# A change to a kernel

A Trainium2 kernel in Tile. Each change is traced through the code before it is run; then its result is given, and at the end why.

## The inputs

From the reference program:

~~~python
D_MODEL = 2048
BATCH = 1
SEQ = 512
DEPTH = 1
CHUNK = 64
PLE_DIM = 256
EPS = 1e-6
A_HEADS = 8
A_HEAD_DIM = 128
A_WIDTH = A_HEADS * A_HEAD_DIM
IDX_HEADS = 16
IDX_DIM = 64
TOPK_MAX = 256
R_HEADS = 8
R_KEY_DIM = 128
R_VAL_DIM = 128
R_WIDTH = R_HEADS * R_VAL_DIM
ROPE_BASE = 10000.0
N_BUCKETS = 32
MAX_DISTANCE = 128
SPLITS = (A_WIDTH, A_WIDTH, A_WIDTH, A_WIDTH,
          IDX_HEADS * IDX_DIM, IDX_DIM, IDX_HEADS,
          R_HEADS * R_KEY_DIM, R_HEADS * R_KEY_DIM,
          R_WIDTH, R_WIDTH,
          D_MODEL, D_MODEL)
IN_WIDTH = int(sum(SPLITS))
SPLIT_POINTS = tuple(int(s) for s in np.cumsum(SPLITS)[:-1])
kernel_name = 'hybrid_dsa_retention_gated_block'
_drawn_inputs = setup_inputs
def setup_inputs(seed: int = 0) -> dict:
    key = jax.random.key(seed)
    ks = jax.random.split(key, 14)
    f32 = jnp.float32
    x = jax.random.normal(ks[0], (BATCH, SEQ, D_MODEL), f32)
    p = jax.random.normal(ks[1], (DEPTH, BATCH, SEQ, PLE_DIM), f32)
    offsets = jax.random.randint(ks[2], (BATCH, 1), 0, 64) * CHUNK
    positions = (offsets + jnp.arange(SEQ)[None, :]).astype(jnp.int32)
    w_in = jax.random.normal(ks[3], (DEPTH, D_MODEL, IN_WIDTH), f32) * D_MODEL ** -0.5
    norm_gain = 1.0 + 0.02 * jax.random.normal(ks[4], (DEPTH, D_MODEL), f32)
    w_a_out = jax.random.normal(ks[5], (DEPTH, A_WIDTH, D_MODEL), f32) * A_WIDTH ** -0.5
    w_b_out = jax.random.normal(ks[6], (DEPTH, R_WIDTH, D_MODEL), f32) * R_WIDTH ** -0.5
    w_o = jax.random.normal(ks[7], (DEPTH, D_MODEL, D_MODEL), f32) * D_MODEL ** -0.5
    ret_gn_gain = 1.0 + 0.02 * jax.random.normal(ks[8], (DEPTH, R_WIDTH), f32)
    w_ple = jax.random.normal(ks[9], (DEPTH, PLE_DIM, D_MODEL), f32) * PLE_DIM ** -0.5
    w_ple_gate = jax.random.normal(ks[10], (DEPTH, D_MODEL, D_MODEL), f32) * D_MODEL ** -0.5
    rel_bias = 0.5 * jax.random.normal(ks[11], (N_BUCKETS, A_HEADS), f32)
    final_gain = 1.0 + 0.02 * jax.random.normal(ks[12], (D_MODEL,), f32)
    return {'x': x, 'p': p, 'positions': positions, 'w_in': w_in, 'norm_gain': norm_gain,
            'w_a_out': w_a_out, 'w_b_out': w_b_out, 'w_o': w_o, 'ret_gn_gain': ret_gn_gain,
            'w_ple': w_ple, 'w_ple_gate': w_ple_gate, 'rel_bias': rel_bias,
            'final_gain': final_gain}
def setup_inputs(seed=0):
    import zlib
    import numpy as np
    out = dict(_drawn_inputs(seed))
    spreads = {}
    factors = {'norm_gain': 4.383, 'ret_gn_gain': 8.0, 'rel_bias': 3.247, 'final_gain': 2.908}
    for name, (base, spread) in spreads.items():
        noise = np.random.default_rng([zlib.crc32(name.encode()), seed]).standard_normal(out[name].shape)
        drawn = base * np.exp(spread * noise) if base else spread * noise
        out[name] = __import__('jax').numpy.asarray(drawn.astype(out[name].dtype))
    for name, factor in factors.items():
        out[name] = (out[name] * factor).astype(out[name].dtype)
    return out
~~~

## The kernel

This version passes the check below. Parts that the changes do not touch are left out, as marked.

~~~python
import collections
import contextlib
import heapq
import math
import concourse.bass as bass
import concourse.tile as tile
from concourse import mybir
F32 = mybir.dt.float32
F32R = mybir.dt.float32r
BF = mybir.dt.bfloat16
F16 = mybir.dt.float16
I32 = mybir.dt.int32
AF = mybir.ActivationFunctionType
OP = mybir.AluOpType
L = 512
D = 2048
KT = D // 128
NH = 8
NT = L // 128
EPS = 1e-6
NEG = -1e30
TOFF = [0, 128, 384, 768]
JOFF = [0, 512, 1024]
IOFF = [0, 0, 256, 640]
TWO_PI_INV = 1.0 / (2.0 * math.pi)
ROUND = 12582912.0
PI_A, PI_B = 6.25, 0.03125
# ... lines 28 to 34 stand in the diff
    with contextlib.ExitStack() as ctx:
        cp = ctx.enter_context(tc.tile_pool(name="consts", bufs=1))
        up = ctx.enter_context(tc.tile_pool(name="slots", bufs=U_BUFS))
        bp = ctx.enter_context(tc.tile_pool(name="big", bufs=BIG_BUFS))
        wp = ctx.enter_context(tc.tile_pool(name="weights", bufs=W_BUFS))
        sm = ctx.enter_context(tc.tile_pool(name="small", bufs=8))
        pp = ctx.enter_context(tc.tile_pool(name="psum", bufs=8, space=bass.MemoryType.PSUM))
        dp = ctx.enter_context(tc.tile_pool(name="dram", bufs=1, space=bass.MemoryType.DRAM))
        if MANUAL:
            ctx.enter_context(tc.manual_schedule())
        def U(name, dt=F32):
            return up.tile([128, L], dt, name=name, tag="u")
        def B(name, dt=F32):
            return bp.tile([128, 1280], dt, name=name, tag="b")
        def P(name):
            return pp.tile([128, L], F32, name=name, tag="p")
        def S(name, n):
            return sm.tile([128, n], F32, name=name, tag=f"s{n}")
        def tok(t):
            return slice(128 * t, 128 * t + 128)
        raws = []
        units = []
        loaded = {}
        raw_tiles = {}
        unfinished = {}
        state = {"raw": 0, "split": 0, "rate": BG_RATE, "hold": False, "owed": False}
        in_raws, in_big, added = set(), set(), set()
        def raw(src, k0, nk, cols, plus=None):
            raws.append((src, k0, nk, cols, plus))
            return len(raws) - 1
        def block(src, chunks, cols=128):
            ids, k0 = [], 0
            for nk in chunks:
                ids.append(len(units))
                units.append((raw(src, k0, nk, cols), None, nk, cols))
                k0 += nk
            return ids
        def block_pair(s1, s2):
            b11, b12, b21, b22 = (s1, 0), (s2, 0), (s1, 8), (s2, 8)
            first = len(units)
# ... lines 75 to 78 left out
            return list(range(first, first + 7))
        def block_wide_pair(s1, s2):
            ks = range(0, 8, 2)
            t = [raw(s2, k, 2, 512, (s2, k + 8)) for k in ks]
            w11, w21, w22 = ([raw(s, k + o, 2, 512) for k in ks] for s, o in ((s1, 0), (s1, 8), (s2, 8)))
            s = [raw(s1, k, 2, 512, (s2, k)) for k in ks]
            in_big.update(t)
            first = len(units)
            for r, plus in ((t, (s1, 0)), (w11, None), (w21, None), (w22, None), (t, (s1, 8)), (t, None), (s, None)):
                units.extend((r[n], plus and (plus[0], plus[1] + k), 2, 512) for n, k in enumerate(ks))
            return [list(range(i, i + 4)) for i in range(first, first + 28, 4)]
        def view(t, nk, cols):
            return t.rearrange("p a c -> p (a c)")[:, 0:nk * cols].rearrange("p (a c) -> p a c", c=cols)
        def add_block(r, b):
            src, k0 = b
            _, _, nk, cols, _ = raws[r]
            pool.dma_start(out=view(raw_tiles[r], nk, cols), in_=src[:, k0:k0 + nk, :], accum_op=OP.add)
        def load_to(n):
            need = max((u[0] for u in units[:n]), default=-1) + 1
            while state["raw"] < need:
                i = state["raw"]
                src, k0, nk, cols, plus = raws[i]
                if nk * cols <= L and i < 4:
                    t = U("wraw4").rearrange("p (a c) -> p a c", c=128)
                elif i in in_big:
                    t = B("wt").rearrange("p (a c) -> p a c", c=128)
                else:
                    t = wp.tile([128, 8, 128], F32, name="wraw", tag="wraw", bufs=RAW_BUFS)
                sp.dma_start(view(t, nk, cols), src[:, k0:k0 + nk, :])
                raw_tiles[i] = t
                if plus is not None:
                    later(12 if i in in_big else 0, lambda i=i, plus=plus: add_block(i, plus))
                state["raw"] += 1
        def split_to(n, lag=1):
            while state["split"] < min(n, len(units)):
                i = state["split"]
                load_to(i + 1)
                r, plus, nk, cols = units[i]
                if r in unfinished:
                    unfinished[r]()
                raw = view(raw_tiles[r], nk, cols)
                if i in in_raws:
                    t = wp.tile([128, 2, 512], F32R, name="whl", tag="wraw", bufs=RAW_BUFS)
                    h, l = t[:, 0:1], t[:, 1:2]
                elif nk * cols == L:
                    h, l = (U(n, F32R).rearrange("p (a c) -> p a c", c=cols) for n in ("wh4", "wl4"))
                else:
                    h, l = (view(wp.tile([128, 8, 128], F32R, name=n, tag=n), nk, cols) for n in ("wh", "wl"))
                act.activation(h, raw, AF.Copy)
                def rest(r=r, plus=plus, l=l, raw=raw, h=h):
                    if unfinished.pop(r, None) is None:
                        return
                    dve.tensor_sub(l, raw, h.bitcast(F32))
                    if isinstance(plus, int):
                        dve.tensor_add(raw, raw, view(raw_tiles[plus], nk, cols))
                    elif plus is not None:
                        later(ADD_LAG if r in in_big and r not in added else 0, lambda: add_block(r, plus))
                        added.add(r)
                unfinished[r] = rest
                later(lag, rest)
                loaded[i] = (h, l)
                state["split"] += 1
        todo = collections.deque()
        bg = collections.deque()
        soon = []
        tick = [0, 0]
        def later(n, f):
            if n <= 0:
                return f()
            tick[1] += 1
            heapq.heappush(soon, (tick[0] + n, tick[1], f))
        def step():
            tick[0] += 1
            while soon and soon[0][0] <= tick[0]:
                heapq.heappop(soon)[2]()
# ... lines 154 to 160 stand in the diff
        def drain():
            while todo or soon:
                step()
        def ksteps(ids):
            return [(i, k) for i in ids for k in range(units[i][2])]
        def gemms(jobs, ahead=None, order=None, each=None):
            pss = [P(j[4]) for j in jobs]
            seqs = [ksteps(j[0]) for j in jobs]
            late = order is not None
            order = order or range(len(seqs[0]))
            for s in order:
                for ps, seq, (_, w, parts, c, _) in zip(pss, seqs, jobs):
                    i, k = seq[s]
                    if k == 0:
                        split_to(i + (ahead or AHEAD) - (late and s > 0))
                        load_to(i + AHEAD + LOADS)
                    h, l = loaded[i]
                    a, b = parts[s][0][:, c], parts[s][1][:, c]
                    o = ps[:w.stop - w.start, c]
                    pe.matmul(o, h[:, k, w], a, start=(s == order[0]), stop=False)
                    pe.matmul(o, h[:, k, w], b, start=False, stop=False)
                    pe.matmul(o, l[:, k, w], a, start=False, stop=(s == order[-1]))
                    step()
                if each is not None:
                    each(s)
            return pss
        ALL = slice(0, L)
        def gemm(ids, parts, name, c=ALL, order=None):
            return gemms([(ids, slice(0, 128), parts, c, name)], order=order)[0]
        LO, HI = slice(0, 256), slice(256, 512)
        PRODUCTS = ("s3", "a11", "a12", "s4", "s2", "a22", "s1")
        RUNS = [(n, part) for part, ns in enumerate(((0, 1), (0, 1), (2, 3), (2, 3, 4), (4, 5), (5, 6), (6,)))
# ... lines 193 to 196 left out
        def gemm_pair(ids, X, done, late=False):
            p, v, q, r = (P("ps_" + n) for n in ("p", "v", "q", "r"))
            E = {}
            def copy(n, src):
                E[n] = U(n)
                act.activation(E[n], src, AF.Copy)
# ... lines 203 to 206 left out
            def last():
# ... lines 208 to 224 left out
            for at, (n, part, ks) in enumerate(runs):
                at = max(at - 4, 0) if late else at
                i, o = ids[n], banks[n]
                if at in SPLIT_AT and not (late and at == 2):
                    split_to(ids[0] + SPLIT_AT[at], 5 if at == 2 else 1)
                if at in LOAD_AT:
                    load_to(ids[LOAD_AT.index(at)] + AHEAD + LOADS)
                w, c = loaded[i][part], (ALL, LO)[part]
                first = ended[n] == 0
                for k in ks:
                    ended[n] += 1
                    pe.matmul(o[:, c], w[:, k], X[PRODUCTS[n]][k][:, c], start=(n < 4 and first and k == 0),
                              stop=(ended[n] == 16), skip_group_check=True)
                    count += 1
                    if count % 2 == 0:
                        step()
                if ended[n] == 16 and n in after:
                    after[n]()
        def combos(lo, hi, name, keep=None):
            X = {n: [None] * 8 for n in PRODUCTS}
            T = {}
            def parts(n, k, src, sign=1.0):
                t = U(name + n, F32R)
                act.activation(t[:, LO], src, AF.Copy, scale=sign)
                if sign > 0:
                    dve.tensor_sub(t[:, HI], src, t[:, LO].bitcast(F32))
                else:
                    dve.scalar_tensor_tensor(t[:, HI], src, sign, t[:, LO].bitcast(F32), op0=OP.mult, op1=OP.subtract)
# ... lines 253 to 255 left out
                else:
                    later(6, lambda: sp.dma_start(dst, t.bitcast(F32)))
# ... lines 258 to 264 left out
            def one(k, i):
# ... lines 266 to 268 left out
                elif i == 1:
                    sums(k)
                    parts("s3", k, T[k][1][:, LO])
                elif i == 2:
                    parts("s1", k, T[k][0][:, LO])
                    parts("s2", k, T[k][0][:, HI])
                else:
                    parts("s4", k, T.pop(k)[1][:, HI])
                    parts("a22", k, hi(k)[:, HI])
            return X, one
        X_STEPS = 4
# ... lines 280 to 289 stand in the diff
            for n in (2 * h, 2 * h + 1):
                g, m = ((GB, 2 * n), (GA, 2 * n - 16))[n >= 8]
                u_g.append(block_pair(col(g, m), col(g, m + 1)))
        u_rz = [block_pair(col(RZ, m), col(RZ, m + 1)) for m in range(0, NH, 2)]
        u_qk = [block_pair(col(AQ, h), col(AK, h)) for h in range(NH)]
        u_az = [block_pair(col(AZ, h), col(AZ, h + 1)) for h in range(0, NH, 2)]
        u_wb = [block(w_b[m], (8,)) for m in range(16)]
        PAIRED = [m + 8 * i for m in range(8) for i in range(2)]
        u_wa = {m: block(w_a[m], (8,)) for m in PAIRED}
        u_d = [block_pair(w_o[m], w_o[m + 8]) for m in range(8)]
        u_p = [block(w_ple[:, 8 * q:8 * q + 8], (8,)) for q in range(MF // 4)]
        u_e = [block(w_gate[m], K8) for m in range(MF)]
        u_t = block(w_gt[0], (2,) * 3 + (1,) * 10, 512), block(w_pt[0], (1, 1), 512)
        in_raws.update(u_t[0][3:3 + IN_RAWS])
        g_sb = cp.tile([128, 40], F32, name="g_sb")
        act.dma_start(g_sb, gains)
# ... lines 306 to 312 stand in the diff
                sp.dma_start(t, xT[:, k, :])
                xs.append(t)
            elif k % 2 == 0:
                t = B("xk2")
                sp.dma_start(t[:, 0:1024].rearrange("p (a c) -> p a c", a=2), xT[:, k:k + 2, :])
                xs += [t[:, 0:512], t[:, 512:1024]]
        cs = cp.tile([128, 130], F32, name="cs")
        ident, invf, halfpi = cs[:, 0:128], cs[:, 128:129], cs[:, 129:130]
# ... lines 321 to 329 left out
        hparts = []
        acc = [None, None]
        def rms_acc(src, k, c=ALL):
            sq = U("sq")
            act.activation(sq[:, c], src, AF.Square)
            i = k % 2
            if acc[i] is None:
                acc[i] = sq
            else:
                (pool, dve)[i].tensor_add(acc[i][:, c], acc[i][:, c], sq[:, c])
        wact = cp.tile([128, 16], F32, name="wact")
        act.activation(wact, mhalf, AF.Copy)
        ps_w = P("ps_warm")
# ... lines 343 to 345 left out
        def x_split(k):
            h = U("hh", F32R)
            l = U("hl", F32R)
            act.activation(h, xs[k], AF.Copy, scale=ng[:, k:k + 1])
            dve.scalar_tensor_tensor(l, xs[k], ng[:, k:k + 1], h.bitcast(F32), op0=OP.mult, op1=OP.subtract)
            hparts.append((h, l))
        def rstd_nat(name, ts=range(NT)):
            ps = P("ps_ms")
            for t in ts:
                pe.matmul(ps[:, t:t + 1], acc[0][:, tok(t)], ones[:, 0:1], start=True, stop=True)
            r = cp.tile([128, NT], F32, name=name)
            c = slice(ts[0], ts[-1] + 1)
            dve.tensor_scalar(r[:, c], ps[:, c], 1.0 / D, EPS, op0=OP.mult, op1=OP.add)
            pool.tensor_tensor(r[:, c], r[:, c], mhalf[:, c], op=OP.pow)
            return r
        def bcast(r, name, ts=range(NT)):
            ps = P("ps_bc")
            for t in ts:
                pe.matmul(ps[:, tok(t)], r[:, t:t + 1].to_broadcast([128, 128]), ident, start=True, stop=True)
            o = U(name)
            c = slice(128 * ts[0], 128 * ts[-1] + 128)
            act.activation(o[:, c], ps[:, c], AF.Copy)
            return o, ps
        x_split(0)
        split_to(1)
        step()
        x_split(1)
        split_to(2)
        step()
        sp.dma_start(cs, cst)
        sp.dma_start(pos_i, posb)
        sp.dma_start(posq_i, posq)
        sp.dma_start(tb, tab)
# ... lines 379 to 391 stand in the diff
            act.activation(ta[0:64, 128:], ps[0:64, 128:], AF.Copy)
            act.activation(tz[64:128, 128:], ps[64:128, 128:], AF.Copy)
            dve.tensor_sub(ta[64:128, 128:], ps[0:64, 128:], ta[0:64, 128:].bitcast(F32))
# ... lines 395 to 404 stand in the diff
            R["nat"] = rstd_nat("r_nat")
            acc[0] = acc[1] = None
            r2w = cp.tile([128, NT], F32, name="r2w")
# ... lines 408 to 426 stand in the diff
            dve.tensor_scalar(krs, kmv.rearrange("p (t c) -> p t c", c=2)[:, :, 1], EPS, None, op0=OP.add)
            pool.tensor_tensor(krs, krs, mhalf[:, 0:NT], op=OP.pow)
            R["k"] = kn, kmv, krs
        def f_keys2():
            kn, kmv, krs = R["k"]
            kd = U("kd")
            for t in range(NT):
                c = slice(128 * t, 128 * t + 64)
                for s in range(2):
                    dve.tensor_scalar(kd[:, 128 * t + 64 * s:128 * t + 64 * s + 64], kn[:, c],
                                      kmv[:, 2 * t:2 * t + 1], krs[:, t:t + 1], op0=OP.subtract, op1=OP.mult)
            R["kd"] = kd
        def f_keys3():
            ps = P("ps_kT")
            for t in range(NT):
                pe.transpose(ps[:, tok(t)], R["kd"][:, tok(t)], ident)
            ikh = U("ikh", F32R)
            ikl = U("ikl", F32R)
            act.activation(ikh, ps, AF.Copy)
            dve.tensor_sub(ikl, ps, ikh.bitcast(F32))
            R["ik"] = ikh, ikl
# ... lines 448 to 451 left out
        def f_bcast():
            R["b"] = bcast(R["nat"], "r_b")[0]
        def f_pos():
            rel_i = U("rel_i", I32)
            pool.tensor_tensor(rel_i, pos_i, pos_i[:, 0:1].to_broadcast([128, L]), op=OP.subtract)
# ... lines 457 to 459 left out
            dve.tensor_scalar(thr, thr, tb[:, 64:65], -1.0, op0=OP.add, op1=OP.mult)
            dl = R["dl"] = cp.tile([128, 32], F32, name="dl")
            dve.scalar_tensor_tensor(dl, tb[:, 32:64], tb[:, 65:66], tb[:, 0:32], op0=OP.mult, op1=OP.add)
            da = U("da")[:, 0:32]
            dve.scalar_tensor_tensor(da, dl, -1.0, dl, op0=OP.mult, op1=OP.max)
            d8 = R["d8"] = S("d8", 8)
            dve.max(d8, da)
        def f_table1():
            R["pd"] = P("ps_d")
            pe.matmul(R["pd"][:, 0:128], R["d8"][:, 0:1].to_broadcast([128, 128]), ident, start=True, stop=True)
        def f_table2():
            d8, dl = R["d8"], R["dl"]
            dve.max(d8, R["pd"][:, 0:128])
# ... lines 473 to 476 left out
            dve.tensor_scalar(up_to.bitcast(I32), e.bitcast(I32), -1.0, 268.0 * 2 ** 23, op0=OP.mult, op1=OP.add)
            dve.tensor_scalar(d_back.bitcast(I32), e.bitcast(I32), 1.0, -15.0 * 2 ** 23, op0=OP.mult, op1=OP.add)
            dve.tensor_scalar(dl, dl, up_to, None, op0=OP.mult)
# ... lines 480 to 482 left out
        def f_rope1():
            ang = U("ang")
            dve.tensor_copy(ang, pos_i)
            dve.tensor_scalar(ang, ang, invf, None, op0=OP.mult)
            kk = U("kk")
            dve.tensor_scalar(kk, ang, TWO_PI_INV, ROUND, op0=OP.mult, op1=OP.add)
            dve.tensor_scalar(kk, kk, ROUND, None, op0=OP.subtract)
            R["ang"], R["kk"] = ang, kk
        def f_turns(i):
            ang = R["ang"]
            for c in (PI_A, PI_B, PI_C, PI_D)[2 * i:2 * i + 2]:
                dve.scalar_tensor_tensor(ang, R["kk"], -c, ang, op0=OP.mult, op1=OP.add)
            if i:
                dve.tensor_scalar(ang, ang, PI_CLAMP, -PI_CLAMP, op0=OP.min, op1=OP.max)
        def f_rope2():
            ang = R["ang"]
            st = U("st")
            act.activation(st, ang, AF.Sin)
            dve.scalar_tensor_tensor(ang, ang, -1.0, ang, op0=OP.mult, op1=OP.max)
            ct = U("ct")
            act.activation(ct, ang, AF.Sin, scale=-1.0, bias=halfpi)
# ... lines 504 to 510 stand in the diff
        later(96, f_rope1)
        later(104, lambda: f_turns(0))
        later(112, lambda: f_turns(1))
        later(120, f_rope2)
        def index_score(n, lhsT, t):
            ikh, ikl = R["ik"]
            ln = 128 * (t + 1)
            ps = P("ps_is")
            q = lhsT[:, tok(t)]
# ... lines 520 to 523 left out
            if n == 0 and t == 1:
                R["isc"] = B("isc")
            a = R["isc"][:, IOFF[t]:IOFF[t] + ln]
            if n == 0:
                dve.tensor_scalar(a, rl[:, :ln], wq[:, t, n:n + 1], None, op0=OP.mult)
            else:
                dve.scalar_tensor_tensor(a, rl[:, :ln], wq[:, t, n:n + 1], a, op0=OP.mult, op1=OP.add)
        def index_tile(m, ix):
            if m > 1:
                todo.extend(N3)
            for s in range(2):
                for t in range(1, NT):
                    todo.append(lambda s=s, t=t: index_score(2 * m + s, ix[s], t))
        x_away = [(n, k) for k in range(X_AWAY) for n in PRODUCTS[4:]]
        hd = dp.tile([len(x_away), 128, L], F32, name="hd")
        x_at = {nk: hd[i] for i, nk in enumerate(x_away)}
        xn = {}
        def xn_load(k):
            for i in (k, k + 8):
                xn[i] = U("xn")
                sp.dma_start(xn[i], xT[:, i, :])
        def xn_norm(k):
            for i in (k, k + 8):
                dve.scalar_tensor_tensor(xn[i], xn[i], ng[:, i:i + 1], R["b"], op0=OP.mult, op1=OP.mult)
        Xh, h_step = combos(lambda k: xn[k], lambda k: xn[k + 8], "h", lambda n, k: x_at.get((n, k)))
        def x_steps(k):
# ... lines 550 to 556 stand in the diff
        mneg = cp.tile([128, 1280], BF, name="mneg")
        def f_masks():
            for t in range(1, NT):
                o = IOFF[t] + 128 * t + 64
                dve.memset(R["isc"][0:64, o:o + 64], -3.2e38)
            dve.memset(mneg[:, 0:128], 0.0)
            dve.memset(mneg[0:64, 64:128], NEG)
        todo.append(f_masks)
        state["rate"] = BG_RATES[0]
        def topk_round(t, last):
            a = R["isc"][:, IOFF[t]:IOFF[t] + 128 * (t + 1)]
# ... lines 568 to 570 left out
            if last:
                dve.tensor_scalar(mneg[:, TOFF[t]:TOFF[t] + 128 * (t + 1)], a, -3.3e38, NEG,
                                  op0=OP.is_gt, op1=OP.mult)
        scr = dp.tile([NH, 128, 1280], F32, name="scr")
# ... lines 575 to 582 left out
        def bias_mm(b):
# ... lines 584 to 586 left out
            ps = P("ps_bias")
# ... lines 588 to 594 left out
        def bias_out(b, ps):
# ... lines 596 to 598 left out
            act.activation(e[:, :ln * len(gs)], ps[:, :ln * len(gs)], AF.Copy, scale=d_back)
            for n, g in enumerate(gs):
                dst = bass.AP(tensor=scr.tensor, offset=scr.offset + 16 * (g % 8) * 1280 + TOFF[t],
                              ap=[[1280, 16], [128 * 1280, NH], [1, ln]])
                later(14 + 4 * n, lambda dst=dst, n=n: pool.dma_start(out=dst, in_=e[:, ln * n:ln * n + ln]))
# ... lines 604 to 606 left out
        rounds = [lambda r=r, t=t: topk_round(t, r == 15) for r in range(16) for t in range(1, NT)]
        bg.append(lambda: xn_load(0))
        for k in range(8):
            bg.extend(x_steps(k))
        bg.extend([lambda: None] * 3)
        bg.extend(rounds)
        bg.append(lambda: state.update(rate=BG_RATES[3]))
        banks = [(t, tuple(range(8 * t + g, 8 * t + g + n))) for t, n in reversed(tuple(enumerate((4, 2, 1, 1))))
                 for g in range(0, 8, n)]
        for n in range(0, len(banks), 2):
            two = banks[n:n + 2]
            bg.extend([lambda b=b, i=i: bias_mask(b, i) for b in two for i in range(4 * len(b[1]))])
            bg.append(lambda two=two: later(6, lambda: bias_banks(two)))
        def split(src, name, lag=0):
            h = U(name + "h", F32R)
            l = U(name + "l", F32R)
            later(lag, lambda: act.activation(h, src, AF.Copy))
            later(lag and lag + 1, lambda: dve.tensor_sub(l, src, h.bitcast(F32)))
# ... lines 625 to 629 left out
        def values(ids, name, each=lambda s: None):
            pss = [P("ps_vn") for _ in range(NT)]
            seq = ksteps(ids)
            for s, (i, k) in enumerate(seq):
                if k == 0:
                    split_to(i + AHEAD)
                    load_to(i + AHEAD + LOADS)
# ... lines 637 to 662 stand in the diff
                E[i] = o
                b = U("rb")
                act.activation(b[0:64, :], o[64:128, :], AF.Copy)
                act.activation(b[64:128, :], o[0:64, :], AF.Copy)
                later(3, lambda: dve.tensor_mul(o, o, ct))
                later(5, lambda: dve.tensor_mul(b, b, st))
                later(7, lambda: dve.tensor_add(o, o, b))
                if i:
                    for n, f in steps:
                        later(n, f)
# ... lines 673 to 677 left out
            def scores():
                ps = E["ps"] = P("ps_rs")
                for t in range(NT):
                    pe.matmul(ps[:, tok(t)], E[1][:, tok(t)], E[0][:, tok(t)], start=True, stop=True)
            def decay():
                at = E["at"] = U("at")
                dve.tensor_mul(at.rearrange("p (t q) -> p t q", t=NT), E["ps"].rearrange("p (t q) -> p t q", t=NT),
                               dect[:, None, 0:128].to_broadcast([128, NT, 128]))
            def turn(src, n):
                ps = P("ps_t")
                for t in range(n):
                    pe.transpose(ps[:, tok(t)], src[:, tok(t)], ident)
                return ps[:, 0:128 * n]
            def keys(i):
                if i == 0:
                    E["pk"] = turn(E[1], 3)
                else:
                    E["kn"] = U("kn")
                    act.activation(E["kn"][:, 0:384], E["pk"], AF.Copy, scale=dect[:, 256:257])
            def states(i):
                if i == 0:
                    ps = E["ps"] = P("ps_kv")
                    for t in range(3):
                        pe.matmul(ps[:, tok(t)], E["kn"][:, tok(t)], rv[:, tok(t)], start=True, stop=True)
                elif i == 1:
                    E["s"] = U("state")
                    act.activation(E["s"][:, 0:128], E["ps"][:, 0:128], AF.Copy)
                else:
                    for t in (1, 2):
                        dve.scalar_tensor_tensor(E["s"][:, tok(t)], E["s"][:, tok(t - 1)], g128, E["ps"][:, tok(t)],
                                                 op0=OP.mult, op1=OP.add)
            def values_out(t):
                if t == 0:
                    E["py"] = P("ps_y")
                    E["st"] = S("gst", 24)
                    E["mv"] = S("gmv", 8)
                o = E["py"][:, tok(t)]
                pe.matmul(o, E["at"][:, tok(t)], rv[:, tok(t)], start=True, stop=(t == 0))
                if t:
                    pe.matmul(o, E["qt"][:, tok(t - 1)], E["s"][:, tok(t - 1)], start=False, stop=True)
            def norm():
                st, mv, py = E["st"], E["mv"], E["py"]
                for t in range(NT):
                    dve.bn_stats(st[:, 6 * t:6 * t + 6], py[:, tok(t)])
                for t in range(NT):
# ... lines 723 to 725 left out
                pool.tensor_tensor(rs, rs, mhalf[:, 0:NT], op=OP.pow)
                E["rs"] = rs
            def scale():
                mv, rs = E["mv"], E["rs"]
                yn = U("yn")
                for t in range(NT):
                    dve.tensor_scalar(yn[:, tok(t)], E["py"][:, tok(t)], mv[:, 2 * t:2 * t + 1], rs[:, t:t + 1],
                                      op0=OP.subtract, op1=OP.mult)
                E["yn"] = yn
            def back(i):
                if i == 0:
                    E["pt"] = turn(E["yn"], NT)
                else:
                    E["yT"] = U("yT")
                    act.activation(E["yT"], E["pt"], AF.Copy, scale=gn[:, h:h + 1])
                    later(2, lambda: sp.dma_start(yd[h], E["yT"]))
            steps = [(9, queries), (24, scores), (24, lambda: keys(0)), (28, decay), (29, lambda: keys(1))]
            steps += [(n, lambda i=i: states(i)) for i, n in enumerate((39, 41, 43))]
            steps += [(51, lambda t=t: values_out(t)) for t in range(NT)]
            steps += [(57, norm), (70, scale), (90, lambda: back(0)), (94, lambda: back(1))]
            return rotate
        x_wanted = collections.deque(x_away)
        def x_load(s):
            if s in X_BACK:
                n, k = x_wanted.popleft()
                Xh[n][k] = U("h" + n, F32R)
# ... lines 752 to 758 stand in the diff
                (pool if big and j % 2 else act).dma_start(out=vd[i, j], in_=v)
            if big and t < NT - 1:
                b = B("avhl", F32R)
                a, l, h = b[:, 0:L].bitcast(F32), b[:, 0:L], b[:, L:2 * L]
            else:
                a = U("av")
            f(a, x, y)
            if t == NT - 1:
                return later(lags[2], lambda: store(6, a))
            if not big:
                h, l = U("avh", F32R), U("avl", F32R)
            later(lags[0], lambda: act.activation(h, a, AF.Copy))
            later(lags[1], lambda: dve.tensor_sub(l, a, h.bitcast(F32)))
            later(lags[2], lambda: store(2 * t, h.bitcast(F32)))
            later(lags[2] + 4, lambda: store(2 * t + 1, l.bitcast(F32)))
        def values_pair(ids):
            banks = {}
            E = {}
            def copy(n, b):
                E[n] = [U(n) for _ in range(2)]
                for j in range(2):
                    act.activation(E[n][j], banks[b][j], AF.Copy)
            def out(f, b, n, i, half, at=(0, 0), *rest):
                for j in range(2):
                    later(at[j], lambda j=j: value_out(i, 2 * half + j, f, banks[b][j], E[n][j], *(rest or ((2, 3, 10),))))
            def last():
# ... lines 785 to 787 left out
            after = {
# ... lines 789 to 793 left out
                6: last,
            }
            for n, b in enumerate("vpqrpvp"):
                if b not in banks:
                    banks[b] = [P("ps_v" + b) for _ in range(2)]
                seq = ksteps(ids[n])
                for s, (i, k) in enumerate(seq):
                    if k == 0:
                        split_to(i + AHEAD)
                        load_to(i + AHEAD + LOADS)
                    x_load(KT + 8 * n + s)
                    h, l = loaded[i]
                    x = Xh[PRODUCTS[n]][s]
                    for j in range(2):
                        a, c = x[:, tok(j)], x[:, tok(2 + j)]
# ... lines 809 to 864 left out
        def attention_head(h):
            hc = slice(128 * (h % 4), 128 * (h % 4) + 128)
# ... lines 867 to 1033 left out
        todo.extend([lambda k=k: r_split(k) for k in R_ORDER])
# ... lines 1035 to 1092 left out
        todo.extend([lambda j=j: residual(MF + j) for j in range(4)])
        todo.extend([None] * 6 + [b_sum] + [None] * 5 + [b_rms, None, None, turn_r])
        def wide(ids, parts, pss, ms, natural):
            seq = ksteps(ids)
            for s, (i, k) in enumerate(seq):
# ... lines 1098 to 1103 left out
                first, last = s == 0, s == len(seq) - 1
# ... lines 1105 to 1140 left out
        def a_out(m):
# ... lines 1142 to 1145 left out
            elif m % 2:
                t = ypair[m // 2][:, 0:2 * L].rearrange("p (a c) -> p a c", a=2)
                o = out[:, m - 1:m + 1, :] if m < MF else out_a[:, m - MF - 1:m - MF + 1, :]
                sp.dma_start(o, t[:, :, A])
        todo.extend([None] * 4 + [a_rms, None, a_bc])
        todo.extend([lambda m=m: (a_out(m), a_out(m + 1)) for m in range(0, 16, 2)])
        pg, pw = P("ps_tg"), [P("ps_tw") for _ in range(2)]
# ... lines 1153 to 1157 left out
        split_to(len(units))
        for c, o in zip((LO, HI), pw):
            for n, (i, k) in enumerate(seq):
                h, l = loaded[i]
# ... lines 1162 to 1165 left out
                step()
        drain()
        pns = [P("ps_yn") for _ in range(MF // 4)]
        for m in range(MF):
            pe.transpose(pns[m // 4][:, tok(m % 4)], ys[m][:, C3], ident)
        sq = U("sq")
        for i, c in enumerate((LO, HI)):
# ... lines 1173 to 1176 left out
        dve.scalar_tensor_tensor(e, r3[:, 0:1], 1.0 / D, e, op0=OP.mult, op1=OP.add)
        rms, rl = cp.tile([128, 1], F32, name="rms"), cp.tile([128, 1], F32, name="rl")
        act.activation(rms, r3[:, 1:2], AF.Sqrt, scale=1.0 / D, bias=e)
# ... lines 1180 to 1183 left out
        act.activation(s, s, AF.Copy, scale=rl)
        sp.dma_start(out_b[:, MF * 128:], s)
        for q in range(MF // 4):
            o = U("yo")
            if q == 1:
                act.activation(o, pns[q], AF.Copy, scale=rl)
# ... lines 1190 to 1195 stand in the diff
W_BUFS = 3
RAW_BUFS = 7
IN_RAWS = 2
AHEAD = 3
LOADS = 5
BG_RATE = 4
BG_RATES = (2, 5, 40, 7, 7)
ADD_LAG = 24
X_AWAY = 4
# ... lines 1205 to 1210 stand in the diff
ROW = [15, 14, 13, 12, 11, 10, 9, 8, 7, 6, 5, 4, 3, 2, 1, 0,
       17, 18, 19, 20, 21, 22, 23, 24, 25, 26, 27, 28, 29, 30, 31]
def _layout(x, p, positions, w_in, norm_gain, w_a_out, w_b_out, w_o, ret_gn_gain,
            w_ple, w_ple_gate, rel_bias, final_gain):
    import numpy as np
    f32 = np.float32
    def tiles(w, c=128):
        k, n = w.shape
        return np.ascontiguousarray(w.reshape(k // 128, 128, n // c, c).transpose(2, 1, 0, 3))
    def chans(v):
        return v.reshape(-1, 128).T
    w = np.asarray(w_in)[0]
    o = {}
    o["xT"] = np.ascontiguousarray(np.asarray(x)[0].T.reshape(KT, 128, L).transpose(1, 0, 2))
    o["pT"] = np.ascontiguousarray(np.asarray(p)[0, 0].T.reshape(2, 128, L).transpose(1, 0, 2))
    pos = np.asarray(positions)[0]
    o["posb"] = np.ascontiguousarray(np.broadcast_to(pos[None, :], (128, L)))
# ... lines 1228 to 1236 stand in the diff
    o["w_ple"] = np.ascontiguousarray(
        np.asarray(w_ple)[0].reshape(2, 128, 16, 128).transpose(1, 2, 0, 3).reshape(128, 32, 128))
    o["w_gate"] = tiles(np.asarray(w_ple_gate)[0])
    o["w_gt"] = tiles(np.asarray(w_ple_gate)[0][:, 1536:], 512)
    o["w_pt"] = tiles(np.asarray(w_ple)[0][:, 1536:], 512)
    o["fgb"] = np.ascontiguousarray(np.broadcast_to(np.asarray(final_gain)[None, 1536:], (128, 512)))
    tab = np.asarray(rel_bias)
    t = np.zeros((128, 66), f32)
# ... lines 1245 to 1251 left out
    o["gains"] = np.ascontiguousarray(np.concatenate(
        [chans(np.asarray(norm_gain)[0]), chans(np.asarray(final_gain)), chans(np.asarray(ret_gn_gain)[0])], axis=1))
    c = np.zeros((128, 130), f32)
    c[:, :128] = np.eye(128)
    c[:, 128] = np.tile((10000.0 ** (-np.arange(64) / 64.0)).astype(f32), 2)
    c[:, 129] = math.pi / 2
    o["cst"] = c
    s = np.arange(128)[:, None]
    q = np.arange(128)[None, :]
    dec = np.zeros((128, NH, 257))
    for h in range(NH):
        g = math.log(1.0 - 2.0 ** (-5.0 - h))
        dec[:, h, :128] = np.where(q // 64 >= s // 64, np.exp(g * np.abs(q - s)), 0.0) * 128.0 ** -0.5
        dec[:, h, 128:256] = np.exp(g * (q + 1.0))
        dec[:, h, 256] = np.exp(g * (127.0 - s[:, 0])) * 128.0 ** -0.5
# ... lines 1267 to 1269 left out
def _assemble(y, ya, yb):
    import numpy as np
    def rows(t):
        return t.transpose(2, 1, 0).reshape(t.shape[2], -1)
    return np.concatenate([np.concatenate([rows(y), rows(ya)], axis=1), yb])[None]
def kernel(**inputs):
    import numpy as np
# ... lines 1277 to 1284 left out
    with tile.TileContext(nc) as tc:
        block_kernel(tc, *args)
    r = run_bass_kernel_spmd(nc, [arrays], core_ids=[0])
    return _assemble(*(np.asarray(r.results[0][n]) for n in OUTS))
~~~

## The check

Each version is built for the chip and then run in the instruction-level simulator with its race detector on. The run must end, and the outputs must be finite and agree with the reference within bounds. A version can fail by a data race, a semaphore race, a deadlock, NaN or inf, wrong values, a read of memory that it has not written, or a refusal by the build. The simulator fills memory that was never written with NaN and refuses most reads of bytes that still belong to an earlier tile. Tile gives a tile its slot at its first write; tiles of one tag take their slots in the order in which the code first writes them, while other ready work may be reordered; a deadlock over slots is found when the kernel is built.

## Change 1, to the kernel above

~~~diff
--- before.py
+++ after.py
@@ -28,7 +28,7 @@
 PI_C = 0.00193500518798828125
 PI_D = 2.0 * math.pi - PI_A - PI_B - PI_C
 PI_CLAMP = 3.1415925
-def block_kernel(tc, xT, pT, posb, posq, w_in, w_v, w_ik, w_a, w_b, w_o, w_ple, w_gate,
+def block_kernel(tc, xT, pT, posb, posq, w_in, w_v, w_r, w_ik, w_a, w_b, w_o, w_ple, w_gate,
                  w_gt, w_pt, fgb, tab, gains, cst, dec, out, out_a, out_b):
     nc = tc.nc
     pe, dve, act, pool, sp = nc.tensor, nc.vector, nc.scalar, nc.gpsimd, nc.sync
@@ -154,7 +154,7 @@
             f = todo.popleft() if todo else None
             if f is not None:
                 f()
-            elif bg and (tick[0] % state["rate"] == 0 or state["owed"]):
+            elif bg and ((tick[0] + PHASE) % state["rate"] == 0 or state["owed"]):
                 state["owed"] = state["hold"]
                 if not state["hold"]:
                     bg.popleft()()
@@ -280,10 +280,10 @@
         K8 = (8, 8)
         col = lambda g, m: w_in[g + m]
         AQ, AK, AZ, IQ, RQ, RK, RZ, GA, GB = 0, 8, 16, 24, 32, 40, 48, 56, 72
-        u_ik = block(w_ik, (1,) * 4 + (2,) * 6, 464)
+        u_ik = block(w_ik, (1,) * KT, 640)
         u_iq = [None] * 3 + [block(col(IQ, m), K8) for m in range(3, 8)]
-        u_rv = [block(w_v[i], (2,) * 8, 512) for i in range(2)]
-        u_av = block_wide_pair(w_v[2], w_v[3])
+        u_rv = [block(w_r[i], (2,) * 8, RV[2] - RV[1]) for i in range(2)]
+        u_av = block_wide_pair(w_v[0], w_v[1])
         u_r, u_g = [], []
         for h in range(NH):
             u_r.append(block_pair(col(RQ, h), col(RK, h)))
@@ -306,7 +306,7 @@
         ng, fg, gn = g_sb[:, 0:16], g_sb[:, 16:32], g_sb[:, 32:40]
         xs = []
         for k in range(KT):
-            if k in (1, 2, 3, 4, 5, 7, 9, 11, 13, 15):
+            if 0 < k <= RAW_BUFS:
                 load_to(state["raw"] + 1)
             if k < 10:
                 t = U("xk")
@@ -379,13 +379,31 @@
         for k in range(2, KT):
             todo.append(lambda k=k: x_split(k))
             if k == 2:
-                todo.extend([None] * 3)
+                todo.extend([None] * 6)
             else:
-                todo.extend([None, None if k % 2 else lambda k=k: rms_acc(xs[k // 2 - 2], k // 2 - 2)] + [None] * (k < 6))
+                todo.extend([None, None if k % 2 else lambda k=k: rms_acc(xs[k // 2 - 2], k // 2 - 2)]
+                            + [None] * (4 if k < 6 else 2))
         for k in range(6, KT):
             todo.extend([lambda k=k: rms_acc(xs[k], k), None])
-        ps_ikw, *ps_iqs = gemms([(u_ik, slice(0, 80), hparts, ALL, "ps_ikw")]
-                                 + [(u_ik, slice(a, a + 128), hparts, slice(128, L), "ps_iq") for a in (80, 208, 336)], 2)
+        ps_n, ps_iqs = [P("ps_vn") for _ in range(NT)], [P("ps_iq") for _ in range(3)]
+        N0 = 80 + RV[1]
+        for s, i in enumerate(u_ik):
+            split_to(i + 2)
+            load_to(i + AHEAD + LOADS)
+            (h, l), (a, b) = loaded[i], hparts[s]
+            first, last = s == 0, s == KT - 1
+            for t in range(NT):
+                o = ps_n[t][:, 0:N0]
+                pe.matmul(o, a[:, tok(t)], h[:, 0, 0:N0], start=first, stop=False)
+                pe.matmul(o, b[:, tok(t)], h[:, 0, 0:N0], start=False, stop=False)
+                pe.matmul(o, a[:, tok(t)], l[:, 0, 0:N0], start=False, stop=last)
+                step()
+            for j in range(3):
+                o, c, w = ps_iqs[j][:, 128:], slice(128, L), slice(N0 + 128 * j, N0 + 128 * j + 128)
+                pe.matmul(o, h[:, 0, w], a[:, c], start=first, stop=False)
+                pe.matmul(o, h[:, 0, w], b[:, c], start=False, stop=False)
+                pe.matmul(o, l[:, 0, w], a[:, c], start=False, stop=last)
+                step()
         def iq_split(ps):
             ta = U("ta", F32R)
             tz = U("tz", F32R)
@@ -395,10 +413,12 @@
             dve.tensor_sub(tz[0:64, 128:], ps[64:128, 128:], tz[64:128, 128:].bitcast(F32))
             return ta, tz
         R = {}
-        kraw = U("kraw")
-        act.activation(kraw[:80, :], ps_ikw[:80, :], AF.Copy)
-        ix = [iq_split(ps) for ps in ps_iqs[0:2]] + [[]]
-        later(12, lambda i=ix[2]: i.extend(iq_split(ps_iqs[2])))
+        raw_n = [U("raw_n").rearrange("p (a c) -> p a c", a=2) for _ in range(2)]
+        ix3 = [[] for _ in range(3)]
+        for t in range(NT):
+            later(2 + 2 * t, lambda t=t: act.activation(raw_n[t // 2][:, t % 2, 0:N0], ps_n[t][:, 0:N0], AF.Copy))
+        for j in range(3):
+            later(10 + 4 * j, lambda j=j: ix3[j].extend(iq_split(ps_iqs[j])))
         def f_sum():
             dve.tensor_add(acc[0], acc[0], acc[1])
         def f_rnat():
@@ -408,19 +428,22 @@
             dve.tensor_mul(r2w, R["nat"], R["nat"])
             dve.tensor_scalar(r2w, r2w, 2.0 ** -5, None, op0=OP.mult)
             R["r2w"] = r2w
+        rd = dp.tile([NT, 128, 1024], F32, name="rd")
+        def values_keep(src, t, i, at):
+            n = RV[i + 1] - RV[i]
+            v = U("rv")
+            act.activation(v[:, 0:n], src[:, at:at + n], AF.Copy, scale=R["nat"][:, t:t + 1])
+            act.dma_start(rd[t, :, RV[i]:RV[i + 1]], v[:, 0:n])
         wq = cp.tile([128, NT, 16], F32, name="wq")
         def f_keys1():
-            ps = P("ps_kn")
-            for t in range(NT):
-                pe.transpose(ps[:, 128 * t:128 * t + 80], kraw[:80, tok(t)], ident[:80, :80])
             kn = U("kn")
             kst = S("kst", 24)
             kmv = S("kmv", 8)
             for t in range(NT):
                 c = slice(128 * t, 128 * t + 64)
-                dve.tensor_scalar(kn[:, c], ps[:, c], R["nat"][:, t:t + 1], None, op0=OP.mult)
-                dve.tensor_scalar(wq[:, t, :], ps[:, 128 * t + 64:128 * t + 80], R["r2w"][:, t:t + 1], None,
-                                  op0=OP.mult)
+                ps = raw_n[t // 2][:, t % 2]
+                dve.tensor_scalar(kn[:, c], ps[:, 0:64], R["nat"][:, t:t + 1], None, op0=OP.mult)
+                dve.tensor_scalar(wq[:, t, :], ps[:, 64:80], R["r2w"][:, t:t + 1], None, op0=OP.mult)
                 dve.bn_stats(kst[:, 6 * t:6 * t + 6], kn[:, c])
                 dve.bn_aggr(kmv[:, 2 * t:2 * t + 2], kst[:, 6 * t:6 * t + 6])
             krs = S("krs", 4)
@@ -504,7 +527,7 @@
             dve.tensor_scalar(st[0:64, :], st[0:64, :], -1.0, None, op0=OP.mult)
             R["ct"], R["st"] = ct, st
         N3 = [None] * 3
-        todo.extend(N3 * 2 + [f_sum] + N3 * 3 + [f_rnat] + N3 * 3 + [f_bcast, None, f_keys1] + N3 * 3 + [f_keys2] + N3 * 2 + [f_keys3] + N3 * 2)
+        todo.extend(N3 * 2 + [f_sum] + N3 * 3 + [f_rnat] + N3 * 3 + [f_bcast, None, f_keys1] + [lambda t=t: values_keep(raw_n[t // 2][:, t % 2], t, 0, 80) for t in range(NT)] + [None] * 5 + [f_keys2] + N3 * 2 + [f_keys3] + N3 * 2)
         later(80, f_pos)
         later(88, f_table1)
         later(92, f_table2)
@@ -550,7 +573,7 @@
             load = [lambda: xn_load(k + 1)] if k < 7 else []
             return load + [lambda: xn_norm(k)] + [lambda i=i: h_step(k, i) for i in range(X_STEPS)]
         for m in range(3):
-            index_tile(m, ix[m])
+            index_tile(m, ix3[m])
         for m in range(3, 8):
             ix = iq_split(gemm(u_iq[m], hparts, "ps_iq", slice(128, L)))
             index_tile(m, ix)
@@ -637,26 +660,22 @@
                 h, l = loaded[i]
                 a, b = hparts[s]
                 for t in range(NT):
-                    pe.matmul(pss[t], a[:, tok(t)], h[:, k], start=(s == 0), stop=False)
-                    pe.matmul(pss[t], a[:, tok(t)], l[:, k], start=False, stop=False)
-                    pe.matmul(pss[t], b[:, tok(t)], h[:, k], start=False, stop=(s == KT - 1))
+                    o = pss[t][:, 0:RV[2] - RV[1]]
+                    pe.matmul(o, a[:, tok(t)], h[:, k], start=(s == 0), stop=False)
+                    pe.matmul(o, a[:, tok(t)], l[:, k], start=False, stop=False)
+                    pe.matmul(o, b[:, tok(t)], h[:, k], start=False, stop=(s == KT - 1))
                     step()
                 each(s)
             return pss
-        def normal(ps, name, t, dt=F32):
-            v = U(name, dt)
-            act.activation(v, ps, AF.Copy, scale=R["nat"][:, t:t + 1])
-            return v
         yd, bd, zd, qd, kd = (dp.tile([NH, 128, L], F32, name=n) for n in ("yd", "bd", "zd", "qd", "kd"))
         vd = dp.tile([2, 7, 128, L], F32, name="vd")
-        rd = dp.tile([2, NT, 128, L], F32, name="rd")
         def retention(h):
-            hc = slice(128 * (h % 4), 128 * (h % 4) + 128)
+            hc = slice(128 * h, 128 * h + 128)
             g128 = (1.0 - 2.0 ** (-5.0 - h)) ** 128
             dect, rv = U("dect"), U("rvh")
             later(24, lambda: sp.dma_start(dect[:, 0:257], dec[:, h, :]))
             later(32, lambda: sp.dma_start(rv.rearrange("p (t c) -> p t c", t=NT),
-                                           rd[h // 4, :, :, hc].rearrange("t p c -> p t c")))
+                                           rd[:, :, hc].rearrange("t p c -> p t c")))
             ct, st = R["ct"], R["st"]
             E = {}
             def rotate(i, o):
@@ -752,7 +771,7 @@
                 sp.dma_start(Xh[n][k].bitcast(F32), x_at[n, k])
         for i in range(2):
             for t, ps in enumerate(values(u_rv[i], "rv", x_load if i else lambda s: None)):
-                later(3 * t, lambda i=i, t=t, ps=ps: act.dma_start(rd[i, t], normal(ps, "rv", t)))
+                later(3 * t, lambda i=i, t=t, ps=ps: values_keep(ps, t, i + 1, 0))
         state["rate"] = BG_RATES[1]
         def value_out(i, t, f, x, y, lags, big=False):
             def store(j, v):
@@ -1190,6 +1209,7 @@
             else:
                 dve.tensor_scalar(o, pns[q], rl, None, op0=OP.mult)
             (sp, act, sp)[q].dma_start(out_b[:, L * q:L * q + L], o)
+RV = (0, 176, 600, 1024)
 MF = 12
 U_BUFS = 69
 BIG_BUFS = 5
@@ -1205,6 +1225,7 @@
 X_BACK = (4, 6, 8, 10, 12, 14, 22, 24, 26, 28, 30, 32)
 HEAD = 13
 WARM = 10
+PHASE = -48
 MANUAL = True
 THR = [None, -90, -63, -45, -31, -22, -15, -11, -7, -6, -5, -4, -3, -2, -1, 0,
        1, 2, 3, 4, 5, 6, 7, 8, 12, 16, 23, 32, 46, 64, 91]
@@ -1228,9 +1249,9 @@
     o["posq"] = np.ascontiguousarray(np.repeat(pos.reshape(128, 4).T, 32, axis=0))
     o["w_in"] = np.concatenate([tiles(w[:, a:b]) for a, b in
                                 ((0, 2048), (3072, 5120), (5200, 7248), (8272, 13392))])
-    o["w_v"] = np.concatenate([tiles(w[:, a:a + 1024], 512) for a in (7248, 2048)])
-    o["w_ik"] = np.ascontiguousarray(
-        np.concatenate([w[:, 5120:5200], w[:, 4096:4480]], axis=1).reshape(KT, 128, 464).transpose(1, 0, 2))
+    o["w_v"] = tiles(w[:, 2048:3072], 512)
+    o["w_r"] = tiles(w[:, 7248 + RV[1]:7248 + 1024], RV[2] - RV[1])
+    o["w_ik"] = tiles(np.concatenate([w[:, 5120:5200], w[:, 7248:7248 + RV[1]], w[:, 4096:4480]], axis=1), 640)[0]
     o["w_a"] = tiles(np.asarray(w_a_out)[0])
     o["w_b"] = tiles(np.asarray(w_b_out)[0])
     o["w_o"] = tiles(np.asarray(w_o)[0])
~~~

### Trace

1. The hunks in order:
 - Signature gains `w_r`.
 - `step` uses `tick[0] + PHASE`.
 - `u_ik` becomes 16 one-k units of 640 columns; `u_rv` reads `w_r`; `u_av` reads `w_v[0]`, `w_v[1]`.
 - Raws are preloaded for k=1..7.
 - The todo padding grows, and the first gemm becomes a hand loop with 4 `ps_n` and 3 `ps_iqs` banks (tag "p").
 - `kraw` gives way to two `raw_n` slots (tag "u"), with delayed copies and `ix3`.
 - `rd` becomes [4,128,1024]; `values_keep` is new; `f_keys1` loses its transposes.
 - `todo.extend` gets four `values_keep` calls; `index_tile` takes `ix3[m]`.
 - `values` writes 424 columns; `normal` goes; `retention` reads the new `rd`; `RV` and `PHASE` are added; the layout is re-cut.

2. Layout widths. `RV = (0, 176, 600, 1024)`, so `w_ik` has 80+176+384 = 640 columns. `tiles(...,640)[0]` gives [128,16,640], which `src[:, k0:k0+nk, :]` indexes by k. `w_r` covers 848 columns in blocks of 424, shape (2,128,16,424). `w_v` is 2048:3072, two blocks; these are the old blocks 2 and 3 of the concatenation (7248, 2048). The splits put index keys at 5120, index head weights at 5184 and retention values at 7248, so every cut holds the intended columns. The insertion order `w_v`, `w_r`, `w_ik` equals the signature's order. The lines that build `args` are left out.

3. Raw tiles. For nk*cols = 640, `nk * cols <= L and i < 4` is false, so all 16 use tag "wraw" (1024 elements, 7 buffers). The k loop loads raws 0..6. Does raw 7 find a slot? At s=0 `load_to(8)` loads raw 7 into raw 0's slot. Raw 0's readers are the ACT copy in `split_to(1)` and its `rest`, queued with lag 1 and run by the `step()` right after. At s=2 raw 9 needs raw 2; unit 2 was split at s=1 (`split_to(3)`) and its `rest` ran in that trip's first step. At s=15 `load_to(23)` loads raw 22 over raw 15, split at s=14. Every release is emitted before the reuse.

4. Split tiles. 640 is not 512, so `wh`/`wl` come from `wp`, 3 buffers. At trip i the loop splits unit i+1, reusing unit i-2's slot, whose matmuls are already emitted. `l` of unit i+1 is written one step later, in trip i, and read in trip i+1. For units 0 and 1 the two early steps wrote it. After the loop unit 16 is split; the following gemm's `split_to(19)` adds 17 and 18, which makes three live. No tile is read ahead of its writer.

5. Is `hparts[s]` appended in time? There are seven steps per trip. Todo positions: k=2 at pop 1, k=3 at 8, k=4 at 15, k=5 at 22, then k at 29+5(k-6). Trip s begins after 7s pops: k=2 after 14, k=5 after 35, k=15 is popped at 74 against 105. The list has 7+21+50+20 = 98 entries and the loop gives 112 steps, so every `rms_acc` also finishes before `f_sum`.

6. PSUM use: `ps_n` 4 + `ps_iqs` 3 = 7 of 8 banks, each [128,512] fp32. `ps_n` writes 256 columns, `ps_iqs` 384 at 128:512. Each bank holds one group: start only on the first product at s=0, stop on the third at s=15. The Trainium skill's PSUM page says a starting matmul clears bits over its whole bank, and no two groups share one here. The following `gemm(u_iq[3])` needs an eighth; `ps_warm` holds none after its last access, though that access is in left-out lines before this loop. Ticks after the loop: `ps_n` copies at 2,4,6,8; `ps_iqs` splits at 10,14,18. That gemm runs 16 steps. At 17 `f_rnat` takes `ps_ms`; live are `ps_iqs[2]`, the m=4 bank and this one. No PE write waits on a copy emitted after it.

7. Operands. `a[:, tok(t)]` is a 128-column stationary F32R, `h[:, 0, 0:256]` moving; out is [tokens, 256]. The second family has 128 weight columns against 384 tokens. Both stay under 512 moving columns. The three products hh, bh, al match the old ones. Legal.

8. `raw_n`: two slots seen as [128,2,256]; `0:N0` is 0:256, so each half is filled exactly. Readers: `f_keys1` is todo position 6+1+9+1+9+3 = 29, after the copies at tick 8. It reads 0:64 and 64:80, per token, exactly what the removed transpose gave. `values_keep` at positions 30..33 reads 80:256, 176 columns, and writes `rd[t, :, 0:176]`. `R["nat"]` comes from `f_rnat` at position 17. All bytes read have been written.

9. `ix3[j]` is filled at ticks 10, 14, 18. `index_tile` takes the list as its own argument and its lambdas evaluate `ix[s]` when popped, after position 52; the loop's rebinding of `ix` does not reach them. Each list then has two members. `iq_split` reads 128: only, which the matmuls wrote.

10. U slots. Near tick 33: 32 `hparts`, 2 `raw_n`, 8 split tiles, `kn`, `r_b`, up to 4 "rv" and a few temporaries, around 50 of 69. During the loop: 32, ten `xk`, some squares; the four old `wraw4` are gone. No shortage.

11. `PHASE = -48`: the old gemm gave 64 steps, the new loop 112, a difference of 48, so the background modulo is unshifted. The `later(80...)` entries are relative to the current tick. The new todo list keeps its length: nine Nones became 4 calls and 5 Nones. The old list left two entries over (66 against 64), a shift of two ticks only.

12. `values`: `h[:, k]` is 424 wide, nk*cols = 848 fits 1024. `pss[t][:, 0:424]` matches, and `values_keep(ps, t, i + 1, 0)` reads n = 424 and writes 176:600, then 600:1024. The lags 0,3,6,9 are as before, so bank overlap between i=0 and i=1 keeps its timing. The three parts cover 1024 columns without overlap.

13. `retention` reads `rd[:, :, hc]`, hc = 128h..128h+128, as [128,4,128]. Head 1 (128:256) spans parts 0 and 1, head 4 (512:640) spans parts 1 and 2; all parts are emitted at most 9 ticks after the values gemms, and the whole of `values_pair` precedes in the printed order. Tile's dependency tracking orders the DRAM read after the writes. Whether `normal` or `kraw` is used in left-out lines cannot be told; no printed line uses them.

14. Weighing: no fault was followed to a failure. The riskiest new access is the PSUM occupation of seven banks with delayed evacuation, closed by `later(2 + 2 * t, ...)` and `later(10 + 4 * j, ...)` running within the next gemms while one bank stays free. Second is the cross-part `rd` read, closed by the `RV` ranges. The forecast is a pass, with the remaining doubt on unseen lines.

Verdict before the run: it passes the check (chance of passing: 88 in 100).

### Result

The version passed the check.

## Why change 1 passed

A near version deadlocked:

~~~text
DeadlockException: Deadlock detected!
Tile wraw_109 (needed by I-110, InstDMACopy from kernel.py::107) is waiting for a slot of tag 'wraw' (without tag= or offset=, a tile's tag is its name) of pool 'weights' (bufs=7); all of that tag's slots are held by wraw_101, wraw_105, wraw_81, wraw_85, wraw_89, wraw_93, wraw_97.
If the tiles on a line above must be live at the same time, raise bufs= for their tag or give some of them another tag.
  line 1306, in kernel: with tile.TileContext(nc) as tc:
~~~

From that version to this one:

~~~diff
--- before.py
+++ after.py
@@ -307,5 +307,5 @@
         xs = []
         for k in range(KT):
-            if k:
+            if 0 < k <= RAW_BUFS:
                 load_to(state["raw"] + 1)
             if k < 10:
~~~

The tightest place is the preload in the k loop. Every `u_ik` unit now has 640 columns, so `nk * cols <= L and i < 4` fails and all raws go to tag "wraw", which has `RAW_BUFS = 7` slots. `if 0 < k <= RAW_BUFS:` loads raws 0 to 6 and stops. Raw 7 is loaded by `load_to(i + AHEAD + LOADS)` in trip 0, after `split_to(1)` and the next `step()` have emitted both readers of raw 0.

The near version has `if k:`. At k=8 it asks for an eighth "wraw" tile. The message agrees: wraw_109 waits and seven tiles hold the slots.

Why no slot frees is likely this. The load waits on the sp queue, and the `xk` loads of k=8 and 9 stand behind it. `x_split(0)` takes its tag "u" slots after those `xk` tiles in code order, and the ACT copy that reads raw 0 comes after `x_split(0)`. The message names the tag and its holders, not this chain.

The old kernel preloaded ten raws, but the first four used `wraw4`, so only six took "wraw" slots.

The deciding rule, first writes of one tag in code order into `bufs` slots while `tc.manual_schedule()` makes each engine issue its instructions in the order written, comes from the stated check, the message and the kernel's `MANUAL = True`.

The trace in hindsight. The forecast was right. Step 3 decided it: raws 0..6 fill exactly seven buffers, and raw 7 comes after raw 0's readers are emitted. No step that carries the forecast is false; steps 10 and 13 each hold a slip, named below. Step 14 names the PSUM evacuation as the riskiest place, while the near version broke at the preload that step 3 closes; step 3 did not ask what one more preload would do. Step 6 rested on left-out lines for the last access to `ps_warm`, step 2 for the building of `args`, and step 13 for unseen uses of `normal` and `kraw`. Step 13 also says that the whole of `values_pair` precedes in the printed order; the printed lines do not show this, since they hold only its definition, after that of `retention`, and the calls of both are left out. Step 10's "around 50 of 69" is an estimate; its 8 split tiles are ten at tick 33, because the m=4 gemm ends at tick 32 and its `iq_split` adds two, which leaves the total far below 69. The pass settles these doubts for the build and the simulator; a run on a chip is not run.

To carry over. When a change moves preloaded tiles from one tag to another, count the loads emitted before the last reader of the oldest tile and compare that with the new tag's `bufs`, then look at what queues behind the first load in excess.
